# A change to a kernel

A Trainium2 kernel in raw Bass. Each change is traced through the code before it is run; then its result is given, and at the end why.

## The inputs

From the reference program:

~~~python
D_MODEL = 1024
BATCH = 1
SEQ = 128
DEPTH = 2
DEC_BATCH = 1
DEC_SEQ = 512
PAST_LEN = 128
GRID_W = 64
N_MIXERS = 2
N_MLA = (DEPTH + 1) // 2
N_CONV = DEPTH // 2
N_HEADS = 8
Q_LORA = 512
KV_LORA = 256
QK_NOPE = 128
QK_ROPE = 64
QK_DIM = QK_NOPE + QK_ROPE
V_DIM = 128
ROPE_THETA = 10000.0
CONV_WIDTH = 31
CONV_PAD = (CONV_WIDTH - 1) // 2
D_FF = ((8 * D_MODEL // 3 + 255) // 256) * 256
Q_BLOCK = 128
EPS = 1e-6
kernel_name = "hybrid_mla_conformer_diffusion_step"
_drawn_inputs = setup_inputs
def setup_inputs(seed: int = 0) -> dict:
    key = jax.random.key(seed)
    ks = iter(jax.random.split(key, 64))
    f32 = jnp.float32
    def w(shape, fan_in, mult=1.0):
        return jax.random.normal(next(ks), shape, f32) * (mult * fan_in ** -0.5)
    def gain(shape):
        return 1.0 + 0.02 * jax.random.normal(next(ks), shape, f32)
    def bias(shape):
        return 0.01 * jax.random.normal(next(ks), shape, f32)
    D = D_MODEL
    return {
        "x_prompt": jax.random.normal(next(ks), (BATCH, SEQ, D), f32),
        "x_sample": jax.random.normal(next(ks), (DEC_BATCH, DEC_SEQ, D), f32),
        "cache_ckv": jax.random.normal(next(ks), (DEC_BATCH, N_MLA, PAST_LEN, KV_LORA), f32),
        "cache_kpe": jax.random.normal(next(ks), (DEC_BATCH, N_MLA, PAST_LEN, QK_ROPE), f32),
        "c": jax.random.normal(next(ks), (DEC_BATCH, D), f32),
        "c_ctx": jax.random.normal(next(ks), (D,), f32),
        "w_mod": w((DEPTH, D, 6 * D), D, 0.5),
        "b_mod": bias((DEPTH, 6 * D)),
        "norm_mix": gain((DEPTH, D)),
        "norm_ffn": gain((DEPTH, D)),
        "mla_w_dq": w((N_MLA, D, Q_LORA), D),
        "mla_q_norm": gain((N_MLA, Q_LORA)),
        "mla_w_uq": w((N_MLA, Q_LORA, N_HEADS * QK_DIM), Q_LORA),
        "mla_w_dkv": w((N_MLA, D, KV_LORA + QK_ROPE), D),
        "mla_kv_norm": gain((N_MLA, KV_LORA)),
        "mla_w_ukv": w((N_MLA, KV_LORA, N_HEADS * (QK_NOPE + V_DIM)), KV_LORA),
        "mla_q_hnorm": gain((N_MLA, QK_DIM)),
        "mla_k_hnorm": gain((N_MLA, QK_DIM)),
        "mla_w_o": w((N_MLA, N_HEADS * V_DIM, D), N_HEADS * V_DIM),
        "conv_w_pw1": w((N_CONV, D, 2 * D), D),
        "conv_b_pw1": bias((N_CONV, 2 * D)),
        "conv_w_dw": w((N_CONV, CONV_WIDTH, D), CONV_WIDTH),
        "conv_b_dw": bias((N_CONV, D)),
        "conv_ln_g": gain((N_CONV, D)),
        "conv_ln_b": bias((N_CONV, D)),
        "conv_w_pw2": w((N_CONV, D, D), D),
        "conv_b_pw2": bias((N_CONV, D)),
        "ffn_w_gate": w((DEPTH, D, D_FF), D),
        "ffn_w_up": w((DEPTH, D, D_FF), D),
        "ffn_w_down": w((DEPTH, D_FF, D), D_FF),
    }
def setup_inputs(seed=0):
    import zlib
    import numpy as np
    out = dict(_drawn_inputs(seed))
    spreads = {}
    factors = {'cache_ckv': 6.065,
     'cache_kpe': 8.0,
     'b_mod': 4.171,
     'norm_mix': 2.968,
     'norm_ffn': 6.611,
     'mla_q_norm': 8.0,
     'mla_kv_norm': 2.949,
     'mla_q_hnorm': 8.0,
     'mla_k_hnorm': 8.0,
     'conv_b_pw1': 64.0,
     'conv_b_dw': 52.423,
     'conv_ln_g': 64.0,
     'conv_ln_b': 64.0,
     'conv_b_pw2': 64.0}
    for name, (base, spread) in spreads.items():
        noise = np.random.default_rng([zlib.crc32(name.encode()), seed]).standard_normal(out[name].shape)
        drawn = base * np.exp(spread * noise) if base else spread * noise
        out[name] = __import__('jax').numpy.asarray(drawn.astype(out[name].dtype))
    for name, factor in factors.items():
        out[name] = (out[name] * factor).astype(out[name].dtype)
    return out
~~~

## The kernel

This version passes the check below. Parts that the changes do not touch are left out, as marked.

~~~python
from contextlib import ExitStack
import numpy as np
import concourse.bass as bass
from concourse import mybir
P = 128
F32 = mybir.dt.float32
F32R = mybir.dt.float32r
I32 = mybir.dt.int32
ALU = mybir.AluOpType
ACT = mybir.ActivationFunctionType
CTX, LAT = 128, 512
TOK = CTX + LAT
PAST = 128
KEYS = CTX + PAST + LAT
D = 1024
KT = D // P
HALF = TOK // 2
HEADS, NOPE, ROPE, VD = 8, 128, 64, 128
QK = NOPE + ROPE
QL, KVL = 512, 256
QLT, KVT = QL // P, KVL // P
FF = 2816
FT = FF // P
TAPS, PAD = 31, 15
# ... lines 25 to 33 left out
QT = TOK // P
NKT = KEYS // P
# ... lines 36 to 41 left out
V1 = {"b_mod": 0, "norm_mix": 96, "norm_ffn": 112}
# ... lines 43 to 47 left out
def rope_tables():
# ... lines 49 to 53 left out
    cos = np.concatenate([np.cos(ar), np.cos(ar), np.cos(ac), np.cos(ac)], axis=1).T
    sin = np.concatenate([np.sin(ar), np.sin(ar), np.sin(ac), np.sin(ac)], axis=1).T
    rot = np.zeros((P, P), np.float32)
    q = ROPE // 4
    for b in range(0, P, ROPE // 2):
        for i in range(q):
# ... lines 60 to 68 stand in the diff
HOLD = 12
LAST_DOWN = (1, len(DOWN_K) - 1)
Y_GROUPS = ((0, 4), (4, 7), (7, 8))
# ... lines 72 to 78 stand in the diff
    o += [("qn", 0), ("rb", "ck"), ("pe", 0), "kpstat", ("kn", 0), "kprot", "ctxout", ("rot", 0), ("hstat", 0), ("v", 0), ("rk", 0)]
    for h in range(HEADS):
        o += [("s", h, t) for t in range(QT)]
        more = h + 1 < HEADS
# ... lines 83 to 92 stand in the diff
    def ffn(l):
        r = norm(f"ffn{l}")
        for step, (kind, a, _) in enumerate(ffn_steps()):
            mh = [("mh", step - 1)] if l == 0 and step else []
            if kind == "pair":
# ... lines 98 to 119 left out
def program(nc, x_prompt, x_sample, cache_ckv, cache_kpe, c, c_ctx, w_mod, b_mod, norm_mix, norm_ffn,
# ... lines 121 to 127 left out
    with ctx:
# ... lines 129 to 134 left out
        def sb(name, shape, at, dt=F32):
            return nc.alloc_sbuf_tensor_at(name, shape, dt, offset=at)
        R_X, R_HH, R_HL = region(KT * TOK * 4), region(KT * TOK * 4), region(KT * TOK * 4)
        R_HID = region(2 * HID_SLOTS * TOK * 4)
        R_RAW, R_WH, R_WL = region(2 * UNIT * 4), region(2 * UNIT * 4), region(2 * UNIT * 4)
        R_MOD = region(2 * 1024 * 4)
        R_T = [region(TOK * 4) for _ in range(8)]
        R_P, R_PE = region(4 * TOK * 4 + CTX * 4), region(2 * TOK * 4)
        X = sb("X", [P, KT, TOK], R_X)
        HH = sb("HH", [P, KT, TOK], R_HH, F32R)
        HL = sb("HL", [P, KT, TOK], R_HL, F32R)
        HIDH = sb("HIDH", [P, HID_SLOTS, TOK], R_HID, F32R)
        HIDL = sb("HIDL", [P, HID_SLOTS, TOK], R_HID + HID_SLOTS * TOK * 4, F32R)
        RAW = sb("RAW", [P, 2, UNIT], R_RAW)
        WH = sb("WH", [P, 2, UNIT], R_WH, F32R)
# ... lines 150 to 159 stand in the diff
        TMP = [sb(f"TMP{i}", [P, TOK], R_T[2 + i]) for i in range(2)]
        ACTV = [sb(f"ACTV{i}", [P, TOK], R_T[4 + i]) for i in range(2)]
        SCALED = [TMP[0], TMP[1], SQ[0]]
        LNSQ = [SQ[0], SQ[1], TMP[0], TMP[1]]
        SUM = sb("SUM", [P, TOK], R_T[6])
        RSTD = sb("RSTD", [P, TOK], R_T[7])
        XROWS = sb("XROWS", [P, QT, D], R_HID)
        CROWS = sb("CROWS", [P, KVL + P], R_P)
        TAPROWS = sb("TAPROWS", [TAPS, D], R_P + 2048)
        CQH = sb("CQH", [P, QLT, TOK], R_HID, F32R)
        CQL = sb("CQL", [P, QLT, TOK], R_HID + 10240, F32R)
        CKH = sb("CKH", [P, KVT, KEYS], R_HID + 20480, F32R)
        CKL = sb("CKL", [P, KVT, KEYS], R_HID + 26624, F32R)
# ... lines 173 to 180 left out
        KPSQ = sb("KPSQ", [P, KEYS], R_P + 5120)
        ROPET = sb("ROPET", [P, LAT], R_P + 8192)
        KPRAW = sb("KPRAW", [P, KEYS], R_PE)
        ROPEQ = sb("ROPEQ", [P, LAT], R_T[6] + KEYS * 4)
        RK = sb("RK", [P, KEYS], R_T[6])
        KSQ = sb("KSQ", [P, KEYS], R_T[0])
# ... lines 187 to 199 left out
        QSQ, PEG = TMP[1], TMP[0]
        PESQ = sb("PESQ", [P, TOK], R_MOD + 5376)
# ... lines 202 to 204 left out
        DIAGN = sb("DIAGN", [P, QT, P], R_T[4])
# ... lines 206 to 218 left out
        def small(name, shape, dt=F32):
            n = 4
            for s in shape[1:]:
                n *= s
            at = region((n + 31) // 32 * 32)
            return sb(name, shape, at, dt)
        EYE = small("EYE", [P, P])
        ROT = small("ROT", [P, P])
        ONES = small("ONES", [P, P])
# ... lines 228 to 234 stand in the diff
        GQK = small("GQK", [P, 1])
        RS = small("RS", [P, 4, 12])
        RSI = small("RSI", [P, 12], I32)
        KPSS = small("KPSS", [P, NKT])
        RQ = [small(f"RQ{i}", [P, QT]) for i in range(2)]
        LNSS = small("LNSS", [P, QT])
        HST = small("HST", [P, 12])
        MAX8 = small("MAX8", [P, QT])
        NB8 = small("NB8", [P, QT])
# ... lines 244 to 248 left out
        def sem(name):
            if name not in sems:
                sems[name] = ctx.enter_context(nc.semaphore(name))
            return sems[name]
        mm_done = sem("mm_done")
# ... lines 254 to 256 left out
        mods_landed = [sem(f"mods_landed{i}") for i in range(MOD_SLOTS)]
        moda_landed = [sem(f"moda_landed{i}") for i in range(ROW_SLOTS)]
        bgw_landed = [sem(f"bgw_landed{i}") for i in range(BG_SLOTS)]
        def tile2(name):
            s = T[name] % 4
            return PS[:, 2 * s:2 * s + 2, :]
        def free_of(name):
            return tile_read[T[name] % 4]
        def filled(eng, name):
            eng.wait_ge(mm_done, T[name] + 1)
        def was_read(eng, name):
            eng.wait_ge(free_of(name), T[name] // 4 + 1)
        def tap_done(eng, n):
            i = max(t for t in range(KT) if TAP0[t] <= n)
            j = n - TAP0[i]
            if j == PE_TAPS[i] - 1:
                filled(eng, ("cv", i))
            else:
# ... lines 275 to 284 stand in the diff
            return w[:, c0:c0 + n].rearrange("(k p) n -> p k n", p=P)
        units = []
        def full(kt, w, c0):
            return (kt * 256, [(lambda r, kt=kt: r[:, 0:kt * 256].rearrange("p (k n) -> p k n", k=kt), cols(w, c0))])
        for m in range(0, QLT, 2):
            units.append((("dq", m), *full(KT, w_dq[0], m * P)))
        units.append((("dkv", 0), *full(KT, w_dkv[0], 0)))
        dup = [(lambda r, i=i: r[:, 0:KT * P].rearrange("p (k n) -> p k n", k=KT)[:, :, i * ROPE:(i + 1) * ROPE],
                cols(w_dkv[0], KVL, ROPE)) for i in range(2)]
# ... lines 294 to 333 left out
        NORMS, DIAGS, nsum, ndiag = {}, {}, 0, 0
# ... lines 335 to 341 left out
        for n, tiles in (("mix0", KT), ("cq", QLT), ("ck", KVT), ("ffn0", KT), ("mix1", KT), ("ln", KT), ("ffn1", KT)):
# ... lines 343 to 345 left out
        n_vec, n_late = [0], [0]
        block = ctx.enter_context(nc.Block())
        @block.sync
        def _(sp):
            def vec(dst, src):
                sp.dma_start(dst, src).then_inc(sem("vec_landed"), 16)
                n_vec[0] += 16
            def late(dst, src):
                sp.dma_start(dst, src).then_inc(sem("late_landed"), 16)
                n_late[0] += 16
            rows = lambda a: a.rearrange("(r p) -> r p", p=P)
            flat = lambda a: a.rearrange("l n -> (l n)")
            sp.dma_start(EYE[:], const["eye"]).then_inc(sem("eye_landed"), 16)
# ... lines 359 to 372 left out
            late(CROWS[:, 0:KVL], cache_ckv[0, 0])
            for i in range(2):
                late(CROWS[:, KVL + i * ROPE:KVL + (i + 1) * ROPE], cache_kpe[0, 0])
            for i, (name, _, pieces) in enumerate(units):
                if name == ("head", 0):
                    filled(sp, "mods")
                    sp.dma_start(COS[:], const["cos"]).then_inc(sem("rope_landed"), 16)
                    sp.dma_start(SIN[:], const["sin"]).then_inc(sem("rope_landed"), 16)
                if name == ("wo", 0):
# ... lines 382 to 387 stand in the diff
                    was_read(sp, "ctxout")
                    sp.dma_start(new_ckv[0, 0], CKOUT[:, 0:KVL]).then_inc(sem("stored"), 16)
                    sp.dma_start(new_kpe[0, 0], CKOUT[:, KVL:]).then_inc(sem("stored"), 16)
            for a, b in Y_GROUPS:
                was_read(sp, ("y", b - 1))
                ys = slice(a * P, b * P)
                sp.dma_start(y_prompt[0][:, ys], YROWS[:, 0, ys]).then_inc(sem("y_stored"), 16)
                sp.dma_start(y_sample[0].rearrange("(t p) d -> p t d", p=P)[:, :, ys], YROWS[:, 1:QT, ys]).then_inc(sem("y_stored"), 16)
            sp.wait_ge(sem("stored"), 32)
# ... lines 397 to 407 stand in the diff
                    row_used(pool, i - ROW_SLOTS)
                j, k = divmod(i, KT)
                pool.dma_start(MODA[i % ROW_SLOTS][:], w_mod[0, k * P:(k + 1) * P, 2 * D + j * 512:2 * D + (j + 1) * 512]).then_inc(moda_landed[i % ROW_SLOTS], 16)
            filled(pool, ("o", HEADS - 1, 2))
            pool.wait_ge(sem("stored"), 32)
            def half_rows(i):
                j, k = divmod(i, KT)
                l, c0 = divmod(FIRST_BG * D + j * 512, 6 * D)
                pool.dma_start(BGW[i % BG_SLOTS][:], w_mod[l, k * P:(k + 1) * P, c0:c0 + 512]).then_inc(bgw_landed[i % BG_SLOTS], 16)
# ... lines 417 to 433 left out
            for k in range(KT // 2):
                pool.wait_ge(sem("sq_made"), SQ_BASE["ln"] + 2 * k + 2)
                a, b = LNSQ[2 * k % 4][:], LNSQ[2 * k % 4 + 1][:]
                nc.gpsimd.tensor_tensor(a, a, b, ALU.add).then_inc(sem("ln_pair"), 1)
        @block.tensor
        def _(pe):
            mm = nc.tensor.matmul
            n_unit = [0]
            def begin(name):
                n = T[name]
                if n >= 4:
                    pe.wait_ge(tile_read[n % 4], n // 4)
                return tile2(name)
# ... lines 447 to 498 left out
            def stat(n, before=0, after=0):
# ... lines 500 to 507 left out
            def spread(name, diags, first):
                ps = begin(name)
                for t, d in enumerate(diags):
                    pe.wait_ge(sem("diag_ready"), first + t + 1)
                    ins = mm(ps[:, t // 3, (t % 3) * P:(t % 3 + 1) * P], ONES[:], d, start=True, stop=True)
                ins.then_inc(mm_done, 1)
            diagn = [DIAGN[:, t, :] for t in range(QT)]
            tr = nc.tensor.transpose
            pe.wait_ge(sem("eye_landed"), 16)
            pe.wait_ge(sem("vec_landed"), n_vec[0])
            pe.wait_ge(sem("ones_set"), 1)
            ps = begin("vec")
            tr(ps[:, 0, 0:P], ROWS[:], EYE[:])
            tr(ps[:, 0, P:P + NV2], ROWS2[:], EYE[0:NV2, 0:NV2]).then_inc(mm_done, 1)
            pe.wait_ge(sem("x_landed"), 32)
            for k in range(KT):
                ps = begin(("x", k))
                for t in range(QT):
# ... lines 526 to 558 stand in the diff
                w = unit_begin(("dq", m))
                if m == 0:
                    pair([("dq", 0), ("dq", 1)], w, HH, HL, h_wait(APPLY["mix0"]))
                    continue
                for j in range(2):
# ... lines 564 to 578 left out
            def rotate_keys():
                ps = begin("kprot")
                pe.wait_ge(sem("kpg_ready"), 1)
                mm(ps[:, 0, :], ROT[:], KPSQ[:, KEYS - LAT:KEYS], start=True, stop=True).then_inc(mm_done, 1)
            def cache_rows():
# ... lines 584 to 586 left out
                tr(ps[:, 0, KVL:KVL + ROPE], KPRAW[0:ROPE, 0:CTX], EYE[0:ROPE, 0:ROPE]).then_inc(mm_done, 1)
            def queries(h):
                w = unit_begin(("head", h))
                product(("qn", h), w, 0, QLT, P, CQH, CQL).then_inc(mm_done, 1)
                if h == 0:
                    spread(("rb", "ck"), diagn, DIAGS["ck"])
                if h % 2 == 0:
                    product(("pe", h), w, 1024, QLT, P, CQH, CQL).then_inc(mm_done, 1)
            def keys(h):
                s = U[("head", h)] % 2
                product(("kn", h), (WH[:, s, :], WL[:, s, :]), 512, KVT, 256, CKH, CKL, n=KEYS // 2).then_inc(mm_done, 1)
            def rotate_queries(h):
                if h % 2 == 0:
# ... lines 600 to 637 stand in the diff
            def values(h):
                s = U[("head", h)] % 2
                ps = begin(("v", h))
                for t in range(NKT):
                    o = ps[:, t // 3, (t % 3) * P:(t % 3 + 1) * P]
                    for k in range(KVT):
# ... lines 644 to 649 left out
            def scores(h, t):
                ps = begin(("s", h, t))
                lo, hi = (0, ROPE) if h % 2 == 0 else (ROPE, P)
# ... lines 653 to 660 left out
            def turn(h, t):
                ps = begin(("pt", h, t))
                pe.wait_ge(sem("prob_ready"), QT * h + t + 1)
                if t == 0:
                    tr(ps[:, 0, 0:P], PROBC[:], EYE[:]).then_inc(mm_done, 1)
# ... lines 666 to 688 left out
            pe.wait_ge(sem("ck_ready"), KVT)
# ... lines 690 to 696 left out
            for h in range(HEADS):
# ... lines 698 to 700 left out
                for t in range(QT):
                    scores(h, t)
                more = h + 1 < HEADS
                if more:
                    queries(h + 1)
# ... lines 706 to 714 stand in the diff
                if h < N_ROWS:
                    turn_rows(h)
                if more:
                    values(h + 1)
                    key_spread(h + 1)
# ... lines 720 to 828 left out
        def _(act):
# ... lines 830 to 832 left out
            def round_units(upto):
                while n_hi[0] <= min(upto, len(units) - 1):
                    u = n_hi[0]
                    act.wait_ge(raw_landed[u % 2], landed[u])
                    if u >= 2:
                        filled(act, unit_last[u - 2])
                    n = units[u][1]
                    A(WH[:, u % 2, 0:n], RAW[:, u % 2, 0:n], ACT.Copy).then_inc(hi_done, 1)
                    n_hi[0] += 1
            def square(norm, m, src, tiles=KT):
# ... lines 843 to 847 left out
                A(dst, src, ACT.Square).then_inc(sem("sq_made"), 1)
            def spread_copy(name, dst, n):
# ... lines 850 to 852 left out
                A(dst[:, 3 * P:n * P], ps[:, 1, 0:(n - 3) * P], ACT.Copy).then_inc(free_of(name), 1)
            def apply(norm, l, half):
                for k in range(KT):
                    act.wait_ge(sem("t_ready"), KT * APPLY[norm] + k + 1)
                    for a, b, s in SEGS:
                        ins = A(HH[:, k, a:b], SCALED[k % 3][:, a:b], ACT.Identity,
                                bias=MODV[:, l, s, 24 * half + k:24 * half + k + 1])
                    ins.then_inc(sem("part_hi"), 1)
# ... lines 861 to 880 stand in the diff
                    round_units(U[("dq", m)] + 1)
                filled(act, ("dq", m))
                square("cq", m, tile2(("dq", m))[:, :, 0:HALF], QLT)
                A(row2(CQRAW[:, m, :]), tile2(("dq", m))[:, :, 0:HALF], ACT.Copy).then_inc(free_of(("dq", m)), 1)
            round_units(U[("dkv", 0)] + 1)
            for m in range(KVT):
                filled(act, ("dkv", m))
                square("ck", m, tile2(("dkv", m))[:, :, 0:HALF], KVT)
                A(row2(CKRAW[:, m, :]), tile2(("dkv", m))[:, :, 0:HALF], ACT.Copy).then_inc(free_of(("dkv", m)), 1)
            spread_copy(("rb", "cq"), RSTD, QT)
            round_units(U[("dkv", 2)] + 1)
            for m in range(QLT):
                act.wait_ge(sem("cq_t"), m + 1)
                A(CQH[:, m, :], TMP[m % 2][:], ACT.Copy).then_inc(sem("cq_hi"), 1)
            n = ("dkv", KVT)
            filled(act, n)
            for bank, a, b, t, s in PSEGS:
                to = t if s == 0 else t + PAST
# ... lines 899 to 905 stand in the diff
                n = ("qn", h)
                filled(act, n)
                if h == 0:
                    filled(act, ("rb", "ck"))
                A(row2(QNH[:]), tile2(n)[:, :, 0:HALF], ACT.Copy, scale=GQK[:, 0:1])
                A(row2(QSQ[:]), tile2(n)[:, :, 0:HALF], ACT.Square).then_inc(sem("qn_hi"), 1)
                if h % 2 == 0:
                    n = ("pe", h)
                    filled(act, n)
                    A(row2(PESQ[:]), tile2(n)[:, :, 0:HALF], ACT.Square).then_inc(sem("pe_sq"), 1)
            def keys(h):
# ... lines 917 to 920 left out
                A(k2(KNH[:]), tile2(n)[:, :, 0:KEYS // 2], ACT.Copy).then_inc(sem("kn_hi"), 1)
                if h % 2 == 0:
                    act.wait_ge(sem("q_rotated"), h // 2 + 1)
                    A(QPH[:], PEG[:], ACT.Copy).then_inc(sem("qp_hi"), 1)
            def values(h):
                n = ("v", h)
                filled(act, n)
                A(VH[:].rearrange("p (b j) v -> p b (j v)", b=2), tile2(n)[:, :, 0:3 * P], ACT.Copy).then_inc(sem("v_hi"), 1)
            def round_output(k):
                was_read(act, ("o", k, 2))
                A(OH[:, k, :], O[:, k, :], ACT.Copy).then_inc(sem("o_hi"), 1)
            queries(0)
            spread_copy(("rb", "ck"), RSTD, QT)
            for m in range(KVT):
                act.wait_ge(sem("ck_t"), m + 1)
                A(CKH[:, m, 0:CTX], CKRAW[:, m, 0:CTX], ACT.Copy)
                A(CKH[:, m, CTX + PAST:KEYS], CKRAW[:, m, CTX:TOK], ACT.Copy).then_inc(sem("ck_hi"), 1)
            act.wait_ge(sem("kp_rotated"), 1)
            A(KPH[:], KPSQ[:], ACT.Copy).then_inc(sem("kp_hi"), 1)
            keys(0)
            filled(act, "ctxout")
            A(CKOUT[:], tile2("ctxout")[:, 0, 0:KVL + ROPE], ACT.Copy).then_inc(free_of("ctxout"), 1)
            values(0)
            spread_copy(("rk", 0), RK, NKT)
            for h in range(HEADS):
# ... lines 946 to 952 left out
                for t in range(QT):
                    n = ("pt", h, t)
                    filled(act, n)
                    if t == 0:
                        A(PTCH[:], tile2(n)[:, 0, 0:P], ACT.Copy).then_inc(sem("pt_hi"), 1)
                    else:
                        g, c0 = (t - 1) // 2, (t - 1) % 2 * P
                        for bank, k0, k1 in ((0, 0, 3), (1, 3, 5)):
                            ins = A(PTH[:, g, k0:k1, c0:c0 + P],
                                    tile2(n)[:, bank, 0:(k1 - k0) * P].rearrange("p (k q) -> p k q", q=P), ACT.Copy)
                        ins.then_inc(sem("pt_hi"), 1)
                if h + 1 < HEADS:
                    keys(h + 1)
                else:
                    round_units(U[("wo", 0)])
                    for k in range(HEADS - 1):
# ... lines 969 to 975 stand in the diff
                    a, b = ((0, CTX), (CTX, CTX + 256), (CTX + 256, TOK))[g]
                    A(O[:, h, a:b], tile2(n)[:, 0, 0:b - a], ACT.Copy).then_inc(free_of(n), 1)
                if h + 1 < HEADS:
                    values(h + 1)
                    spread_copy(("rk", h + 1), RK, NKT)
# ... lines 981 to 987 left out
            def half_scale(l, steps):
                for i in range(n_bg[0], n_bg[0] + steps * (l == 0)):
                    act.wait_ge(sem("bgw_first"), i + 1)
                    w = BGW[i % BG_SLOTS][:]
                    A(w, w, ACT.Copy, scale=SC[:, i % KT, 1:2]).then_inc(sem("bgw_scaled"), 1)
                n_bg[0] += steps * (l == 0)
            def ffn(l):
# ... lines 995 to 997 left out
                for kind, a, f0 in ffn_steps():
                    if kind == "pair":
                        round_units(U[("gate", l, a)] + 1)
                        half_scale(l, 2)
                        for j in range(2):
# ... lines 1003 to 1006 left out
                            A(row2(ACTV[j][:]), tile2(n)[:, :, 0:HALF], ACT.Silu).then_inc(free_of(n), 1)
                        round_units(U[("up", l, a)] + 1)
                        half_scale(l, 2)
                        for j in range(2):
                            was_read(act, ("up", l, a + j))
                            A(HIDH[:, (a + j) % HID_SLOTS, :], TMP[j][:], ACT.Copy).then_inc(sem("hid_hi"), 1)
# ... lines 1013 to 1023 left out
            def output_copy(k):
# ... lines 1025 to 1028 left out
                ins.then_inc(free_of(n), 1)
            ffn(0)
            A(WTH[:], WTAP[:], ACT.Copy).then_inc(sem("wth_ready"), 1)
            spread_copy(("rb", "mix1"), RSTD, QT)
            apply("mix1", 1, 0)
            def tap_diagonals(i):
                for j in range(PE_TAPS[i]):
# ... lines 1036 to 1039 left out
                    A(TDL[:, n % DIAG_SLOTS, :], EYE[:], ACT.Copy, scale=WTL[:, i, j:j + 1]).then_inc(sem("tap_lo"), 1)
            def gated(i):
                was_read(act, ("a", i))
                A(GPH[i % 2][:], GP[i % 2][:], ACT.Copy).then_inc(sem("gp_hi"), 1)
# ... lines 1044 to 1046 left out
            for i in range(KT):
# ... lines 1048 to 1051 left out
                c0 = V2["b_pw1"] + KT + i
                A(row2(ACTV[i % 2][:]), tile2(n)[:, :, 0:HALF], ACT.Sigmoid, bias=VT2[:, c0:c0 + 1]).then_inc(free_of(n), 1)
# ... lines 1054 to 1064 left out
            for k in range(KT):
# ... lines 1066 to 1068 left out
                c0 = V2["ln_b"] + k
                A(ACTV[k % 2][:], SCALED[k % 3][:], ACT.Silu, bias=VT2[:, c0:c0 + 1]).then_inc(sem("swish"), 1)
                act.wait_ge(sem("swish"), k + 1)
                A(HH[:, k, :], ACTV[k % 2][:], ACT.Copy).then_inc(sem("part_hi"), 1)
# ... lines 1073 to 1080 left out
        def _(dve):
# ... lines 1082 to 1085 left out
                ins.then_inc(sem("dve_chain"), 1)
                dve.wait_ge(sem("dve_chain"), n_chain[0])
            def split_units(upto):
                while n_lo[0] <= min(upto, len(units) - 1):
                    u = n_lo[0]
                    dve.wait_ge(hi_done, u + 1)
                    n = units[u][1]
                    V.tensor_tensor(WL[:, u % 2, 0:n], RAW[:, u % 2, 0:n], WH[:, u % 2, 0:n].bitcast(F32),
                                    ALU.subtract).then_inc(lo_done, 1)
                    n_lo[0] += 1
            def add_sum(m, a, b):
                if n_add[0] and m > 1:
                    dve.wait_ge(sem("sq_added"), n_add[0])
                V.tensor_tensor(SUM[:], a if m == 1 else SUM[:], b, ALU.add).then_inc(sem("sq_added"), 1)
# ... lines 1100 to 1105 left out
            def rsqrt(n):
                link(V.tensor_scalar(RSI[:, 0:n], RS[:, 0, 0:n].bitcast(I32), 1, None, ALU.arith_shift_right))
                link(V.tensor_scalar(RS[:, 1, 0:n].bitcast(I32), RSI[:, 0:n], -1.0, 1597463007.0, ALU.mult, ALU.add))
                for _ in range(3):
# ... lines 1110 to 1112 left out
                    link(V.scalar_tensor_tensor(out=RS[:, 1, 0:n], in0=RS[:, 3, 0:n], scalar=1.5, in1=RS[:, 1, 0:n],
                                                op0=ALU.add, op1=ALU.mult))
            def norm(n, dim):
                filled(dve, ("stat", n))
                s = ("stat", n)
                V.tensor_scalar(RS[:, 0, 0:QT], tile2(s)[:, 0, 0:QT], 1.0 / dim, EPS, ALU.mult, ALU.add).then_inc(free_of(s), 1)
                was_read(dve, s)
                inverse_root()
            def inverse_root():
# ... lines 1122 to 1139 stand in the diff
                                                     in1=VT1[:, g0:g0 + KT], op0=ALU.add, op1=ALU.mult)
                    link(ins)
            def half_steps(l, steps):
                for i in range(n_bg[0], n_bg[0] + steps * (l == 0)):
                    j, k = divmod(i, KT)
# ... lines 1145 to 1158 left out
            def apply(norm_name, l, half):
# ... lines 1160 to 1169 left out
                for k in range(KT):
# ... lines 1171 to 1175 left out
                    for a, b, s in SEGS:
                        ins = V.scalar_tensor_tensor(out=HL[:, k, a:b], in0=SCALED[k % 3][:, a:b],
                                                     scalar=MODV[:, l, s, 24 * half + k:24 * half + k + 1],
                                                     in1=HH[:, k, a:b].bitcast(F32), op0=ALU.add, op1=ALU.subtract)
                    ins.then_inc(sem("h_ready"), 1)
            def residual(n, m, l, which):
                filled(dve, n)
                for bank, a, b, t, s in PSEGS:
                    g = MODV[:, l, s, 8 * which + m:8 * which + m + 1]
# ... lines 1185 to 1191 stand in the diff
            V.tensor_copy(VT2[:], ps[:, 0, P:P + NV2]).then_inc(free_of("vec"), 1)
            for k in range(KT):
                n = ("x", k)
                filled(dve, n)
                V.tensor_copy(X[:, k, 0:3 * P], tile2(n)[:, 0, 0:3 * P])
                V.tensor_copy(X[:, k, 3 * P:TOK], tile2(n)[:, 1, 0:2 * P]).then_inc(free_of(n), 1)
                if k >= 1:
                    add_square("mix0", k - 1)
            add_square("mix0", KT - 1)
# ... lines 1201 to 1217 stand in the diff
                    split_units(U[("dq", m)] + 1)
                add_square("cq", m, QLT)
            split_units(U[("dkv", 0)] + 1)
            for m in range(KVT):
                if m == 1:
                    filled(dve, ("stat", "cq"))
# ... lines 1224 to 1243 left out
            def queries(h):
# ... lines 1245 to 1247 left out
                V.scalar_tensor_tensor(out=row2(QNL[:]), in0=tile2(n)[:, :, 0:HALF], scalar=GQK[:, 0:1],
                                       in1=row2(QNH[:]).bitcast(F32), op0=ALU.mult, op1=ALU.subtract).then_inc(free_of(n), 1)
                if h % 2 == 0:
                    n = ("pe", h)
                    dve.wait_ge(sem("pe_sq"), h // 2 + 1)
                    V.tensor_scalar(row2(PEG[:]), tile2(n)[:, :, 0:HALF], VT2[:, V2["gq_pe"]:V2["gq_pe"] + 1], None,
                                    ALU.mult).then_inc(free_of(n), 1)
            def keys(h):
                n = ("kn", h)
                dve.wait_ge(sem("kn_hi"), h + 1)
                k2 = lambda r: r.rearrange("p (b t) -> p b t", b=2)
                V.tensor_tensor(k2(KNL[:]), tile2(n)[:, :, 0:KEYS // 2], k2(KNH[:]).bitcast(F32),
                                ALU.subtract).then_inc(free_of(n), 1)
                if h % 2 == 0:
                    n = ("rot", h)
                    filled(dve, n)
                    V.tensor_tensor(ROPEQ[:], tile2(n)[:, 0, :], SIN[:], ALU.mult).then_inc(free_of(n), 1)
# ... lines 1265 to 1267 left out
                    V.tensor_tensor(PEG[:, CTX:TOK], PEG[:, CTX:TOK], ROPEQ[:], ALU.add).then_inc(sem("q_rotated"), 1)
# ... lines 1269 to 1273 left out
            def head_norm(h):
# ... lines 1275 to 1277 left out
                V.tensor_tensor(HST[:, QT:QT + NKT], tile2(n)[:, 0, QT:QT + NKT], KPSS[:], ALU.add).then_inc(free_of(n), 1)
# ... lines 1279 to 1282 left out
                for t in range(NKT):
                    V.tensor_scalar(DIAGK[t][:], EYE[:], RS[:, 1, QT + t:QT + t + 1], None, ALU.mult).then_inc(sem("diag_ready"), 1)
            def values(h):
# ... lines 1286 to 1288 left out
                V.tensor_tensor(v2(VL[:]), tile2(n)[:, :, 0:3 * P], v2(VH[:]).bitcast(F32), ALU.subtract).then_inc(free_of(n), 1)
# ... lines 1290 to 1305 left out
            V.tensor_copy(KPSS[:], tile2("kpstat")[:, 0, 0:NKT]).then_inc(free_of("kpstat"), 1)
            was_read(dve, "kpstat")
            V.tensor_scalar(KPSQ[:], KPRAW[:], VT2[:, V2["gk_pe"]:V2["gk_pe"] + 1], None, ALU.mult).then_inc(sem("kpg_ready"), 1)
# ... lines 1309 to 1311 left out
            V.tensor_tensor(ROPET[:], tile2("kprot")[:, 0, :], SIN[:], ALU.mult).then_inc(free_of("kprot"), 1)
            was_read(dve, "kprot")
            late = KPSQ[:, KEYS - LAT:KEYS]
            link(V.tensor_tensor(late, late, COS[:], ALU.mult))
            V.tensor_tensor(late, late, ROPET[:], ALU.add).then_inc(sem("kp_rotated"), 1)
# ... lines 1317 to 1323 left out
            for h in range(HEADS):
                was_read(dve, ("rk", h))
                def peak(t):
# ... lines 1327 to 1332 left out
                    V.tensor_tensor_reduce(out=o, in0=i0, in1=i1, scale=1.0, scalar=-3.0e38, op0=ALU.mult, op1=ALU.max,
                                           accum_out=MAX8[:, t:t + 1]).then_inc(free_of(n), 1)
# ... lines 1335 to 1349 left out
                for t in range(QT):
                    n = ("pt", h, t)
                    dve.wait_ge(sem("pt_hi"), QT * h + t + 1)
                    if t == 0:
                        V.tensor_tensor(PTCL[:], tile2(n)[:, 0, 0:P], PTCH[:].bitcast(F32), ALU.subtract).then_inc(free_of(n), 1)
                    else:
                        g, c0 = (t - 1) // 2, (t - 1) % 2 * P
# ... lines 1357 to 1360 left out
                        ins.then_inc(free_of(n), 1)
# ... lines 1362 to 1389 left out
            def ffn(l):
# ... lines 1391 to 1393 left out
                for step, (kind, a, f0) in enumerate(ffn_steps()):
                    if kind == "pair":
# ... lines 1396 to 1401 left out
                        for j in range(2):
# ... lines 1403 to 1405 left out
                            V.tensor_tensor(row2(TMP[j][:]), tile2(n)[:, :, 0:HALF], row2(ACTV[j][:]), ALU.mult).then_inc(free_of(n), 1)
# ... lines 1407 to 1418 left out
            V.tensor_tensor(WTL[:], WTAP[:], WTH[:].bitcast(F32), ALU.subtract).then_inc(sem("taps_split"), 1)
# ... lines 1420 to 1422 left out
            def gated(i):
# ... lines 1424 to 1433 left out
                ins.then_inc(free_of(n), 1)
# ... lines 1435 to 1443 left out
            def taps(i, first, end):
# ... lines 1445 to 1449 left out
            def joined(i):
# ... lines 1451 to 1455 left out
                ins.then_inc(free_of(n), 1)
# ... lines 1457 to 1474 left out
            for i in range(KT):
                V.scalar_tensor_tensor(out=row2(Y[:, i, :]), in0=tile2("mu")[:, :, 0:HALF], scalar=-1.0 / D,
                                       in1=row2(Y[:, i, :]), op0=ALU.mult, op1=ALU.add).then_inc(sem("y_centred"), 1)
            V.tensor_copy(MAX8[:, 0:1], tile2("mu")[:, 0, 0:1]).then_inc(free_of("mu"), 1)
            filled(dve, ("stat", "ln"))
            V.tensor_reduce(out=LNSS[:], in_=tile2(("stat", "ln"))[:, 0, 0:QT * KT // 2].rearrange("p (t k) -> p t k", k=KT // 2),
                            op=ALU.add, axis=mybir.AxisListType.X).then_inc(free_of(("stat", "ln")), 1)
# ... lines 1482 to 1523 left out
~~~

## The check

Each version is built for the chip and then run in the instruction-level simulator with its race detector on. The run must end, and the outputs must be finite and agree with the reference within bounds. A version can fail by a data race, a semaphore race, a deadlock, NaN or inf, wrong values, a read of memory that it has not written, or a refusal by the build. The simulator fills memory that was never written with NaN and refuses most reads of bytes that still belong to an earlier tile.

## Change 1, to the kernel above

~~~diff
--- before.py
+++ after.py
@@ -60,9 +60,11 @@
             rot[b + q + i, b + i] = -1.0
             rot[b + i, b + q + i] = 1.0
     return (np.concatenate([cos, cos]).astype(np.float32), np.concatenate([sin, sin]).astype(np.float32), rot)
+COLG = 32
+GROUPS = P // COLG
 N_ROWS = 6
 ROW_SLOTS = 4
-MOD_SLOTS = 7
+MOD_SLOTS = KT
 FIRST_BG = 5
 N_HALF = 2 * (12 - FIRST_BG)
 BG_SLOTS = 6
@@ -72,7 +74,7 @@
 def tile_order():
     o = ["vec"] + [("x", k) for k in range(KT)]
     norm = lambda n: [("stat", n), ("rb", n)]
-    o += [("stat", "mix0"), ("mrow", 0), ("mrow", 1), ("rb", "mix0"), "taps", "cache", "mods"]
+    o += [("stat", "mix0"), ("rb", "mix0"), "late", "mrow", "mods"]
     o += [("dq", m) for m in range(QLT)]
     o += [("dkv", 0), ("stat", "cq"), ("dkv", 1), ("rb", "cq"), ("dkv", 2), ("stat", "ck")]
     even = lambda h, n: [(n, h)] if h % 2 == 0 else []
@@ -83,10 +85,10 @@
         if more:
             o += [("qn", h + 1), *even(h + 1, "pe")]
         o += [("pt", h, t) for t in range(QT)]
+        ma, mb = ([("ma", h)], [("mb", h)]) if h < N_ROWS else ([], [])
         if more:
-            o += [("kn", h + 1), *even(h + 1, "rot"), ("hstat", h + 1)]
-        ma, mb = ([("ma", h)], [("mb", h)]) if h < N_ROWS else ([], [])
-        o += ma + [("o", h, g) for g in range(3)] + mb
+            o += [*even(h + 1, "rot"), ("kn", h + 1), ("hstat", h + 1), *ma]
+        o += [("o", h, g) for g in range(3)] + mb
         if more:
             o += [("v", h + 1), ("rk", h + 1)]
     o += [("wo", m) for m in range(KT)]
@@ -150,10 +152,11 @@
         WL = sb("WL", [P, 2, UNIT], R_WL, F32R)
         MODS_A = sb("MODS_A", [P, 5, 2 * D], R_HH)
         MODS_B = sb("MODS_B", [P, 2, 2 * D], R_HID + 32768)
-        MODS = [MODS_A[:, i] for i in range(5)] + [MODS_B[:, i] for i in range(2)]
-        MROW = sb("MROW", [2, 2 * D], R_MOD)
+        MODS_C = sb("MODS_C", [P, 2 * D], R_T[2])
+        MODS = [MODS_A[:, i] for i in range(5)] + [MODS_B[:, i] for i in range(2)] + [MODS_C[:]]
+        MROW = sb("MROW", [P, 512], R_MOD)
         MODA = [sb(f"MODA{i}", [P, 512], (R_WH, R_WL)[i // 2] + (i % 2 * UNIT + 1536) * 4) for i in range(ROW_SLOTS)]
-        MROWA = sb("MROWA", [2, 512], R_HH + 7 * TOK * 4)
+        MROWA = sb("MROWA", [P, 512], R_HH + 7 * TOK * 4)
         BGW = [sb(f"BGW{i}", [P, 512], R_MOD + 2048 * i if i < 4 else R_P + 8192 + 2048 * (i - 4)) for i in range(BG_SLOTS)]
         BGACC = [sb(f"BGACC{i}", [P, 2, 512], R_P + 4096 * i) for i in range(2)]
         SQ = [sb(f"SQ{i}", [P, TOK], R_T[i]) for i in range(2)]
@@ -228,7 +231,8 @@
         VT1 = small("VT1", [P, P])
         VT2 = small("VT2", [P, NV2])
         WTAP = small("WTAP", [P, KT, TAPS])
-        SC = small("SC", [P, KT, 2])
+        SC = small("SC", [P, KT, COLG])
+        PICK = small("PICK", [P, 2])
         MODV = small("MODV", [P, 2, 2, 48])
         GAIN = small("GAIN", [P, 2, 2, 2, KT])
         GB = small("GB", [P, 2, KT])
@@ -275,10 +279,10 @@
                 eng.wait_ge(sem("tap_used"), TAP0[i] - i + j + 1)
         def row_used(eng, i):
             j, k = divmod(i, KT)
-            if k == KT - 1:
+            if k >= GROUPS:
                 filled(eng, ("ma", j))
             else:
-                eng.wait_ge(sem("rows_used"), (KT - 1) * j + k + 1)
+                eng.wait_ge(sem("rows_used"), j + 1)
         def row2(ap):
             return ap.rearrange("p (b t) -> p b t", b=2)
         def cols(w, c0, n=256):
@@ -382,6 +386,8 @@
                     filled(sp, ("rk", HEADS - 1))
                 if i >= 2:
                     sp.wait_ge(lo_done, i - 1)
+                else:
+                    sp.wait_ge(mods_landed[(3, KT - 1)[i]], 16)
                 for view, src in pieces:
                     sp.dma_start(view(RAW[:, i % 2, :]), src).then_inc(raw_landed[i % 2], 16)
                 if name == ("head", 2):
@@ -397,11 +403,8 @@
             sp.wait_ge(sem("y_stored"), 32 * len(Y_GROUPS))
         @block.gpsimd
         def _(pool):
-            pool.wait_ge(sem("vec_landed"), n_vec[0])
             for k in range(KT):
-                if k >= MOD_SLOTS:
-                    pool.wait_ge(sem("mods_used"), k - MOD_SLOTS + 1)
-                pool.dma_start(MODS[k % MOD_SLOTS], w_mod[0, k * P:(k + 1) * P, 0:2 * D]).then_inc(mods_landed[k % MOD_SLOTS], 16)
+                pool.dma_start(MODS[k], w_mod[0, k * P:(k + 1) * P, 0:2 * D]).then_inc(mods_landed[k], 16)
             filled(pool, ("dkv", 1))
             for i in range(N_ROWS * KT):
                 if i >= ROW_SLOTS:
@@ -526,33 +529,30 @@
                     ins = tr(ps[:, t // 3, (t % 3) * P:(t % 3 + 1) * P], XROWS[:, t, k * P:(k + 1) * P], EYE[:])
                 ins.then_inc(mm_done, 1)
             pe.wait_ge(sem("sc_ready"), 2)
-            rows = [begin(("mrow", i)) for i in range(2)]
+            def late_rows():
+                pe.wait_ge(sem("late_landed"), n_late[0])
+                ps = begin("late")
+                for k in range(KT):
+                    tr(ps[:, 0, k * TAPS:(k + 1) * TAPS], TAPROWS[:, k * P:(k + 1) * P], EYE[0:TAPS, 0:TAPS])
+                for j in range(KVT + 1):
+                    ins = tr(ps[:, 1, j * P:(j + 1) * P], CROWS[:, j * P:(j + 1) * P], EYE[:])
+                ins.then_inc(mm_done, 1)
+            rows = begin("mrow")
             for k in range(KT):
                 if k == KT // 2:
                     stat("mix0")
-                pe.wait_ge(mods_landed[k % MOD_SLOTS], 16 * (k // MOD_SLOTS + 1))
+                if k == KT - 2:
+                    spread(("rb", "mix0"), diagn, DIAGS["mix0"])
+                    late_rows()
+                pe.wait_ge(mods_landed[k], 16)
                 for i in range(4):
-                    ins = mm(rows[i // 2][0:2, i % 2, :], SC[:, k, :], MODS[k % MOD_SLOTS][:, i * 512:(i + 1) * 512],
+                    ins = mm(rows[COLG * i:COLG * (i + 1), 0, :], SC[:, k, :], MODS[k][:, i * 512:(i + 1) * 512],
                              start=(k == 0), stop=(k == KT - 1))
-                    if k == KT - 1 and i % 2:
-                        ins.then_inc(mm_done, 1)
-                if k < KT - 1:
-                    ins.then_inc(sem("mods_used"), 1)
-            spread(("rb", "mix0"), diagn, DIAGS["mix0"])
-            pe.wait_ge(sem("late_landed"), n_late[0])
-            ps = begin("taps")
-            for k in range(KT):
-                ins = tr(ps[:, 0, k * TAPS:(k + 1) * TAPS], TAPROWS[:, k * P:(k + 1) * P], EYE[0:TAPS, 0:TAPS])
-            ins.then_inc(mm_done, 1)
-            ps = begin("cache")
-            for j in range(KVT + 1):
-                ins = tr(ps[:, 0, j * P:(j + 1) * P], CROWS[:, j * P:(j + 1) * P], EYE[:])
             ins.then_inc(mm_done, 1)
             ps = begin("mods")
-            for i in range(2 * KT):
-                if i % KT == 0:
-                    was_read(pe, ("mrow", i // KT))
-                ins = tr(ps[:, 0, 2 * i:2 * i + 2], MROW[:, i * P:(i + 1) * P], EYE[0:2, 0:2])
+            was_read(pe, "mrow")
+            for i in range(4):
+                ins = tr(ps[:, 0, i * P:(i + 1) * P], MROW[:, i * P:(i + 1) * P], EYE[:])
             ins.then_inc(mm_done, 1)
             h_wait = lambda n: (lambda k: pe.wait_ge(sem("h_ready"), KT * n + k + 1))
             for m in range(0, QLT, 2):
@@ -600,38 +600,32 @@
                     ps = begin(("rot", h))
                     was_read(pe, ("pe", h))
                     mm(ps[:, 0, :], ROT[:], PEG[:, CTX:TOK], start=True, stop=True).then_inc(mm_done, 1)
-            def head_stat(h, half=None):
+            def head_stat(h):
                 lo, hi = (0, ROPE) if h % 2 == 0 else (ROPE, P)
                 ps = begin(("hstat", h))
                 pe.wait_ge(sem("qn_hi"), h + 1)
                 pe.wait_ge(sem("pe_sq"), h // 2 + 1)
-                if half is not None:
-                    rows = begin(("ma", half))
-                for k in range(KT):
-                    if half is not None and k < KT - 1:
-                        modulate(rows, half, k)
-                    for t in ((0,), (1,), (2,), (3, 4), (5, 6), (7, 8), (9, 10), ())[k]:
-                        o = ps[:, 0, t:t + 1]
-                        if t < QT:
-                            mm(o, QSQ[:, t * P:(t + 1) * P], ONES[:, 0:1], start=True, stop=False)
-                            mm(o, PESQ[lo:hi, t * P:(t + 1) * P], ONES[lo:hi, 0:1], start=False, stop=True)
-                        else:
-                            if t == QT:
-                                pe.wait_ge(sem("kn_hi"), h + 1)
-                            ins = mm(o, KSQ[:, (t - QT) * P:(t - QT + 1) * P], ONES[:, 0:1], start=True, stop=True)
+                for t in range(QT):
+                    o = ps[:, 0, t:t + 1]
+                    mm(o, QSQ[:, t * P:(t + 1) * P], ONES[:, 0:1], start=True, stop=False)
+                    mm(o, PESQ[lo:hi, t * P:(t + 1) * P], ONES[lo:hi, 0:1], start=False, stop=True)
+                pe.wait_ge(sem("kn_hi"), h + 1)
+                for t in range(NKT):
+                    ins = mm(ps[:, 0, QT + t:QT + t + 1], KSQ[:, t * P:(t + 1) * P], ONES[:, 0:1], start=True, stop=True)
                 ins.then_inc(mm_done, 1)
-                if half is not None:
-                    modulate(rows, half, KT - 1)
-            def modulate(ps, j, k):
-                i = KT * j + k
-                pe.wait_ge(moda_landed[i % ROW_SLOTS], 16 * (i // ROW_SLOTS + 1))
-                ins = mm(ps[0:2, 0, :], SC[:, k, :], MODA[i % ROW_SLOTS][:], start=(k == 0), stop=(k == KT - 1))
-                ins.then_inc(sem("rows_used") if k < KT - 1 else mm_done, 1)
+            def modulate(ps, j, step):
+                for g in range(GROUPS):
+                    i = KT * j + GROUPS * step + g
+                    pe.wait_ge(moda_landed[i % ROW_SLOTS], 16 * (i // ROW_SLOTS + 1))
+                    ins = mm(ps[COLG * g:COLG * (g + 1), 0, :], SC[:, GROUPS * step + g, :], MODA[i % ROW_SLOTS][:],
+                             start=(step == 0), stop=(step == 1))
+                ins.then_inc(mm_done if step else sem("rows_used"), 1)
             def turn_rows(j):
                 ps = begin(("mb", j))
+                pe.wait_ge(sem("pick_made"), 1)
                 was_read(pe, ("ma", j))
                 for i in range(4):
-                    ins = tr(ps[:, 0, 2 * i:2 * i + 2], MROWA[:, i * P:(i + 1) * P], EYE[0:2, 0:2])
+                    ins = mm(ps[:, 0, 2 * i:2 * i + 2], MROWA[:, i * P:(i + 1) * P], PICK[:], start=True, stop=True)
                 ins.then_inc(mm_done, 1)
             def key_spread(h):
                 spread(("rk", h), [d[:] for d in DIAGK], DIAGS[("rk", h)])
@@ -706,9 +700,14 @@
                 for t in range(QT):
                     turn(h, t)
                 if more:
+                    rotate_queries(h + 1)
+                    if h < N_ROWS:
+                        rows = begin(("ma", h))
+                        modulate(rows, h, 0)
                     keys(h + 1)
-                    rotate_queries(h + 1)
-                    head_stat(h + 1, h if h < N_ROWS else None)
+                    head_stat(h + 1)
+                    if h < N_ROWS:
+                        modulate(rows, h, 1)
                 was_read(pe, ("v", h))
                 for g in range(3):
                     weighted(h, g)
@@ -861,20 +860,19 @@
             act.dma_start(XROWS[:, 0, :], x_prompt[0]).then_inc(sem("x_landed"), 16)
             act.dma_start(XROWS[:, 1:QT, :], x_sample[0].rearrange("(t p) d -> p t d", p=P)).then_inc(sem("x_landed"), 16)
             was_read(act, "vec")
+            act.wait_ge(sem("sc_zero"), 1)
             A(SC[:, :, 0], VT2[:, V2["c_ctx"]:V2["c_ctx"] + KT], ACT.Silu).then_inc(sem("sc_ready"), 1)
             A(SC[:, :, 1], VT2[:, V2["c"]:V2["c"] + KT], ACT.Silu).then_inc(sem("sc_ready"), 1)
             for k in range(KT):
                 was_read(act, ("x", k))
                 square("mix0", k, X[:, k, :])
-            round_units(1)
-            for i in range(2):
-                filled(act, ("mrow", i))
-                A(MROW[:, i * D:(i + 1) * D].rearrange("p (b n) -> p b n", b=2), tile2(("mrow", i))[0:2, :, :],
-                  ACT.Copy).then_inc(free_of(("mrow", i)), 1)
             spread_copy(("rb", "mix0"), RSTD, QT)
-            filled(act, "cache")
-            ps = tile2("cache")
-            A(CKH[:, :, CTX:CTX + PAST], ps[:, 0, 0:KVL].rearrange("p (j t) -> p j t", j=KVT), ACT.Copy).then_inc(sem("cache_hi"), 1)
+            filled(act, "late")
+            ps = tile2("late")
+            A(CKH[:, :, CTX:CTX + PAST], ps[:, 1, 0:KVL].rearrange("p (j t) -> p j t", j=KVT), ACT.Copy).then_inc(sem("cache_hi"), 1)
+            round_units(0)
+            filled(act, "mrow")
+            A(MROW[:], tile2("mrow")[:, 0, :], ACT.Copy).then_inc(free_of("mrow"), 1)
             apply("mix0", 0, 0)
             for m in range(QLT):
                 if m % 2 == 0:
@@ -899,7 +897,7 @@
                 ins = A(KPRAW[:, to:to + b - a], tile2(n)[:, bank, a:b], ACT.Copy)
             ins.then_inc(free_of(n), 1)
             was_read(act, n)
-            was_read(act, "cache")
+            was_read(act, "late")
             A(KPSQ[:], KPRAW[:], ACT.Square).then_inc(sem("kpsq_ready"), 1)
             def queries(h):
                 round_units(U[("head", min(h + 1, HEADS - 1))])
@@ -969,7 +967,7 @@
                         round_output(k)
                 if h < N_ROWS:
                     filled(act, ("ma", h))
-                    A(MROWA[:], tile2(("ma", h))[0:2, 0, :], ACT.Copy).then_inc(free_of(("ma", h)), 1)
+                    A(MROWA[:], tile2(("ma", h))[:, 0, :], ACT.Copy).then_inc(free_of(("ma", h)), 1)
                 for g in range(3):
                     n = ("o", h, g)
                     filled(act, n)
@@ -1122,18 +1120,26 @@
                 rsqrt(QT)
                 for t in range(QT):
                     V.tensor_scalar(DIAGN[:, t, :], EYE[:], RS[:, 1, t:t + 1], None, ALU.mult).then_inc(sem("diag_ready"), 1)
-            def mod_read_chunk(n, ch, t0, tiles, c0=0, give=True):
+            def first_chunk(ch):
+                src = tile2("mods")[:, 0, :].rearrange("p (i g c) -> p g i c", i=4, g=GROUPS)[:, 2 * ch:2 * ch + 2]
+                b = VT1[:, V1["b_mod"] + 8 * ch:V1["b_mod"] + 8 * ch + KT].rearrange("p (g i) -> p g i", g=2)
+                for s in range(2):
+                    ins = V.tensor_tensor(MODV[:, 0, s, 8 * ch:8 * ch + KT].rearrange("p (g i) -> p g i", g=2), src[:, :, :, s], b, ALU.add)
+                return ins
+            def mod_read_chunk(n, ch, t0, tiles):
                 l, j = divmod(ch, 6)
                 filled(dve, n)
-                src = tile2(n)[:, 0, c0:c0 + 2 * tiles].rearrange("p (k s) -> p k s", s=2)
+                src = tile2(n)[:, 0, 0:2 * tiles].rearrange("p (k s) -> p k s", s=2)
                 at = 8 * j + t0
                 b = VT1[:, V1["b_mod"] + 48 * l + at:V1["b_mod"] + 48 * l + at + tiles]
                 for s in range(2):
                     ins = V.tensor_tensor(MODV[:, l, s, at:at + tiles], src[:, :, s], b, ALU.add)
-                if give:
-                    ins.then_inc(free_of(n), 1)
-                if j in (1, 4) and t0 + tiles == KT:
+                ins.then_inc(free_of(n), 1)
+                if t0 + tiles == KT:
                     was_read(dve, n)
+                    mod_gains(l, j)
+            def mod_gains(l, j):
+                if j in (1, 4):
                     g0 = V1["norm_mix" if j == 1 else "norm_ffn"] + KT * l
                     for s in range(2):
                         ins = V.scalar_tensor_tensor(out=GAIN[:, l, j // 4, s, :], in0=MODV[:, l, s, 8 * j:8 * j + 8], scalar=1.0,
@@ -1185,7 +1191,11 @@
                     ins = V.scalar_tensor_tensor(out=X[:, m, t:t + b - a], in0=tile2(n)[:, bank, a:b], scalar=g,
                                                  in1=X[:, m, t:t + b - a], op0=ALU.mult, op1=ALU.add)
                 ins.then_inc(free_of(n), 1)
+            V.memset(SC[:], 0.0).then_inc(sem("sc_zero"), 1)
             V.memset(ONES[:], 1.0).then_inc(sem("ones_set"), 1)
+            dve.wait_ge(sem("eye_landed"), 16)
+            V.tensor_reduce(out=PICK[:], in_=EYE[:].rearrange("p (g c) -> p c g", g=GROUPS)[:, 0:2, :],
+                            op=ALU.add, axis=mybir.AxisListType.X).then_inc(sem("pick_made"), 1)
             filled(dve, "vec")
             ps = tile2("vec")
             V.tensor_copy(VT1[:], ps[:, 0, 0:P])
@@ -1201,17 +1211,19 @@
             was_read(dve, "vec")
             link(V.tensor_tensor(GQK[:], VT2[:, V2["gq"]:V2["gq"] + 1], VT2[:, V2["gk"]:V2["gk"] + 1], ALU.mult))
             norm("mix0", D)
-            split_units(1)
-            filled(dve, "taps")
-            V.tensor_copy(WTAP[:].rearrange("p k t -> p (k t)"), tile2("taps")[:, 0, 0:KT * TAPS]).then_inc(free_of("taps"), 1)
-            filled(dve, "cache")
+            filled(dve, "late")
+            V.tensor_copy(WTAP[:].rearrange("p k t -> p (k t)"), tile2("late")[:, 0, 0:KT * TAPS])
             dve.wait_ge(sem("cache_hi"), 1)
-            ps = tile2("cache")
-            V.tensor_tensor(CKL[:, :, CTX:CTX + PAST], ps[:, 0, 0:KVL].rearrange("p (j t) -> p j t", j=KVT),
+            ps = tile2("late")
+            V.tensor_tensor(CKL[:, :, CTX:CTX + PAST], ps[:, 1, 0:KVL].rearrange("p (j t) -> p j t", j=KVT),
                             CKH[:, :, CTX:CTX + PAST].bitcast(F32), ALU.subtract)
-            V.tensor_copy(KPRAW[:, CTX:CTX + PAST], ps[:, 0, KVL:KVL + P]).then_inc(free_of("cache"), 1)
-            for ch in range(2):
-                mod_read_chunk("mods", ch, 0, KT, 16 * ch, ch == 1)
+            V.tensor_copy(KPRAW[:, CTX:CTX + PAST], ps[:, 1, KVL:KVL + P]).then_inc(free_of("late"), 1)
+            split_units(0)
+            filled(dve, "mods")
+            first_chunk(0)
+            first_chunk(1).then_inc(free_of("mods"), 1)
+            was_read(dve, "mods")
+            mod_gains(0, 1)
             apply("mix0", 0, 0)
             for m in range(QLT):
                 if m % 2 == 0:
~~~

### Trace

1. The diff in order.
 - Constants: COLG = 32, GROUPS = 4, MOD_SLOTS = 8.
 - tile_order: "mrow" becomes one tile and taps/cache become "late". rot moves before kn, and ma moves after hstat.
 - Buffers: MODS_C [P, 2048] at R_T[2]; MROW and MROWA become [P, 512]; SC grows to [P, 8, 32]; PICK [P, 2] is new.
 - row_used: rows_used now counts once per half.
 - sync: the first two RAW loads wait for mods_landed[3] and mods_landed[7].
 - gpsimd: eight MODS loads with no waits.
 - PE: four 32-column groups into "mrow"; the mix0 spread and late_rows move inside the k loop at k = 6; "mods" becomes four transposes; head_stat, modulate, turn_rows and the per-head order change.
 - ACT: waits for sc_zero, copies late and mrow, and round_units(0) replaces round_units(1).
 - DVE: memset of SC, PICK reduction, first_chunk, mod_gains, new "late" reads.

2. Tile numbers: vec 0, x 1..8, stat 9, rb 10, late 11, mrow 12, mods 13. `begin("mrow")` takes slot 0 and waits tile_read[0] >= 3, given by tiles 0, 4 and 8. It is begun before stat (slot 1), rb (slot 2) and late (slot 3). mm_done reaches 10, 11, 12, 13 in the order stat, spread, late, mrow. "mods" takes slot 1 and waits for three reads there (1, 5, 9); stat is released by `norm`. No cycle and no double use of a slot.

3. "late" has two readers. ACT copies bank 1 to CKH and increments cache_hi; DVE reads bank 0, waits cache_hi, reads bank 1, then releases. Can the bank 0 read meet ACT in bank 1? They are different banks. KPSQ reads KPRAW after `was_read(act, "late")`, which covers DVE's write to it. Ordered.

4. Column groups. For i = 0, 1, 3 the output is partitions 0:32, 32:64, 96:128 of one bank. The Trainium skill's PSUM page gives has_written clearing per bank and 32-partition quadrant, so the start of one group leaves the others alone. The stationary operand SC[:, k, :] has 32 columns. Columns 2..31 are zero from the memset, and ACT waits `sc_zero` before writing 0 and 1. All 128 output partitions are written before the ACT copy.

5. Transposed layout. Tile i, column 32g + s, partition p holds modulation row s, column 512g + 128i + p, that is tile 4g + i. first_chunk takes g in 2ch..2ch+1 and b_mod as (g i), so the indices agree. PICK sums EYE[p, 32g + c] over g, giving 1 where p mod 32 = c for c = 0, 1. turn_rows then adds four groups holding different k. The two steps cover k = 0..3 and 4..7. Full sum, correct.

6. Row slots: i = 4 waits row_used(0), k = 0, rows_used >= 1, given after step 0's last matmul. i = 8 waits row_used(4), k = 4, ("ma", 0) filled. The groups in step 0 read loads 0..3 and step 1 reads 4..7. No stall cycle.

7. MODS_C: which bytes? It is 2 * 1024 * 4 = 8192 bytes per partition from R_T[2]. Each R_T entry is 2560 bytes. Are they adjacent? `region` itself is left out, but KSQ is 3072 bytes from R_T[0], and ROPEQ starts 3072 bytes into R_T[6] and runs to 5120, exactly two entries; the layout relies on adjacency. MODS_C therefore covers R_T[2], R_T[3], all of R_T[4] (offsets 5120 to 7680) and 512 bytes of R_T[5].

8. Who else uses those bytes before k = 7 is consumed? TMP0/TMP1 sit in R_T[2] and R_T[3]; `apply("mix0", ...)` uses them, after GAIN is made from "mods", so after the k = 7 matmuls. SUM and RSTD are in R_T[6] and R_T[7], SQ in R_T[0] and R_T[1]: outside. `DIAGN = sb("DIAGN", [P, QT, P], R_T[4])` is 5 * 128 * 4 = 2560 bytes: entirely inside MODS_C, columns 1280 to 1919.

9. When is DIAGN written for mix0? DVE runs `norm("mix0", D)`: `filled(dve, ("stat", n))`, one tensor_scalar, `was_read(dve, s)`, inverse_root, then five `V.tensor_scalar(DIAGN[:, t, :], ...)`. PE issues stat at `k == KT // 2`, having waited only mods_landed[0] to mods_landed[3]. Is DVE ordered after the load of MODS[7]? Its increment is mods_landed[7]. The readers of that semaphore are the sync queue for RAW unit 1 and PE at k = 7. DVE's next RAW-related wait, in split_units(0), comes after norm. No printed wait puts that load before the DIAGN writes.

10. Could the queue order close it? All eight loads go on the gpsimd queue, and waiting for 0..3 says nothing about 7; the Trainium skill's DMA page makes only the full completion increment the ordering. The load also follows nothing in DVE, since the gpsimd waits were removed. So the DMA write to MODS_C and the DVE write to DIAGN are unordered on every run.

11. The consequences in either order. PE at k = 6 runs spread reading DIAGN, waiting only diag_ready, and the load may still be writing it. If the load lands first, DVE overwrites columns 1280..1919, and PE at k = 7 multiplies by diagonals for i = 2 and i = 3, spoiling part of the scale chunk. PE must run spread before its k = 7 matmuls, so DIAGN is always written before MODS[7] is read; no schedule gives both readers their data.

12. Remaining: MROW is 2048 bytes at R_MOD, and its read by transposes precedes later BGW use. MROWA ends at R_HH + 19968, inside HH. rotate_queries before keys matches rot before kn in tile order; ACT's keys waits q_rotated, whose PE input no longer depends on kn. Part of that DVE code is left out, and no failure follows from the printed lines.

13. Ranking: the one fault found is the overlap of MODS_C with DIAGN. It gives wrong modulation or wrong RSTD, but the unordered DMA and DVE writes (and the spread read) come earlier, in the first norm, before any output exists. With the race detector on, the expected first failure is a data race in SBUF.

Verdict before the run: it fails with a data race (chance of passing: 4 in 100).

### Result

The version failed with a data race.

~~~text
RaceCondition: Single-core race (core 0)
WRITE(DIAGN_120) without proper synchronization with prior op WRITE(MODS_C_59) that updates mods_landed7 to 16, but this WRITE only waited on mods_landed7 >= 0. The prior op is SDMA packets on SWDGE queue 0 (qPoolDynamic) engines 0,1,2,3,4,5,6,7,8,9,10,11,12,13,14,15 (#7 on engine 0).
Prior Instruction I-437 :  PL DMACopy out=[dt.float32@MODS_C_59_set:[[2048, 128], [1, 2048]]] in=[dt.float32@in_w_mod_set+5505024:[[6144, 128], [1, 2048]]] queue=qPoolDynamic mode=Copy oob_is_err=True cce_op=AluOpType.bypass single_packet=False ant_dge_precooked=False  update:S[mods_landed7]+=16
Current Instruction I-14937 : DVE TensorScalarPtr wait:S[dve_chain]>=12 out=[dt.float32@DIAGN_120_set:[[640, 128], [1, 128]]] in=[dt.float32@EYE_143_set:[[128, 128], [1, 128]], dt.float32@RS_155_set+12:[[48, 128], [1, 1]]] op0=AluOpType.mult reverse0=False op1=AluOpType.bypass reverse1=False apply_transpose=False is_tensor_scalar_addr=False is_scalar_tensor_tensor=False is_tensor_tensor_scan=False negate_second_output=False  update:S[diag_ready]++1
~~~

## Trying a fix

Steps 7 to 9 found it. MODS_C_59 is the tile at R_T[2], loaded by I-437, which raises mods_landed7; DIAGN_120 is written by I-14937 with mods_landed7 >= 0, so without that wait. As step 11 requires, MODS_C needs other bytes: WH's second unit slot is unused until "mrow" is filled.

~~~diff
--- before.py
+++ after.py
@@ -153,5 +153,5 @@
         MODS_A = sb("MODS_A", [P, 5, 2 * D], R_HH)
         MODS_B = sb("MODS_B", [P, 2, 2 * D], R_HID + 32768)
-        MODS_C = sb("MODS_C", [P, 2 * D], R_T[2])
+        MODS_C = sb("MODS_C", [P, 2 * D], R_WH + UNIT * 4)
         MODS = [MODS_A[:, i] for i in range(5)] + [MODS_B[:, i] for i in range(2)] + [MODS_C[:]]
         MROW = sb("MROW", [P, 512], R_MOD)
~~~

A full KT unit has 2048 elements, so slot 1 of WH holds the 8192 bytes. Before "mrow" ACT rounds only unit 0; unit 1 follows filled(act, "mrow"), hence the last MODS[7] matmul. The MODA loads come after ("dkv", 1). No space is added. The remaining risk is a second fault hidden so far, in the column groups, the half-row accumulation or the new rot and kn order, partly in left-out lines. Chance of passing: 80 in 100.

The patched version passed the check.

The run confirms that the race is gone, and the check found no second fault; the patched version was not run on a chip. The try rests in part on left-out lines: `UNIT` and `region` are not printed, and that slot 1 of `WH` holds 2048 elements is inferred from the `full(KT, ...)` units and from the place of `MODA`. The patch cures the fault: the eighth load and the diagonals share no bytes, with no wait added and nothing of the change given up. "As step 11 requires" is false: a wait on the gpsimd queue for `("rb", "mix0")` before that load would also have served.

## Why change 1 failed

The rule is in the message, and the Trainium skill's DMA page agrees: only the full completion increment says that the data landed. Before the change there were seven slots, all within `MODS_A` and `MODS_B`, so no load into `MODS` touched the bytes of `DIAGN`.

A chip would be exposed too: a late DMA can overwrite the diagonals, or an early one can lose its scale columns to DVE. Not run there.

The trace in hindsight. Step 9, prepared by steps 7 and 8, decided it, and the message names the same pair.

Step 11 is false in "no schedule gives both readers their data". `DIAGN` is indeed written before PE reads `MODS[7]` at k = 7, but the load may land after the spread at k = 6 has read the diagonals, and then both reads are right. The race is certain; wrong values are only possible, so step 13's "It gives wrong modulation or wrong RSTD" is too strong as well.

Step 1 is false in "ma moves after hstat": the old order was already kn, rot, hstat, ma, and only rot and kn changed places in `tile_order`. What moved is the PE code, where `begin(("ma", h))` and the first `modulate` now come before `keys(h + 1)`. The verdict does not rest on this.

Step 7 inferred adjacency of the `R_T` entries because `region` is left out; the reported overlap supports it. The column groups, `PICK` sum and row slots of steps 4 to 6 gain support from the patched version's simulator pass, which settles nothing about the chip.

To carry over. When a DMA buffer is laid over scratch regions, add up its bytes and check every read and write of the tensors under that span: each that shares bytes with the buffer must be ordered before the load, or after its completion, for example by a wait for the load's full completion increment.
